# A change to a kernel

A Trainium2 kernel in raw Bass. Each change is traced through the code before it is run; then its result is given, and at the end why.

## The inputs

From the reference program:

~~~python
D_MODEL = 1024
BATCH = 1
SEQ = 128
DEPTH = 1
DEC_BATCH = 1
DEC_SEQ = 1024
PAST_LEN = 128
GRID_W = 64
D_MIX = D_MODEL
D_HY = D_MIX // 2
D_ML = D_MIX - D_HY
ML_HEADS = 4
ML_HD = D_ML // ML_HEADS
CHUNK = 128
HY_BANDS = 16
HY_EMB = 2 * HY_BANDS + 1
HY_FFN = 64
HY_DECAY_TARGET = 1e-2
HY_FAST_DECAY_PCT = 0.3
HY_SLOW_DECAY_PCT = 1.5
HY_MIN_DECAY = math.log(HY_DECAY_TARGET) / HY_SLOW_DECAY_PCT
HY_MAX_DECAY = math.log(HY_DECAY_TARGET) / HY_FAST_DECAY_PCT
D_FF = 2816
N_GATES = 4 * ML_HEADS
N_IN = 3 * D_HY + 4 * D_ML + N_GATES
N_MOD = 6 * D_MODEL
EPS = 1e-6
F32 = jnp.float32
kernel_name = 'hyena_mlstm_prefix_diffusion_step'
~~~

The reference program's inputs, by name, type and shape:

~~~text
x_prompt: float32 [1, 128, 1024]
x_sample: float32 [1, 1024, 1024]
state_mlstm_C: float32 [1, 1, 2, 4, 128, 128]
state_mlstm_n: float32 [1, 1, 2, 4, 128]
state_mlstm_m: float32 [1, 1, 2, 4]
c: float32 [1, 1024]
c_ctx: float32 [1024]
ada_w: float32 [1, 1024, 6144]
ada_b: float32 [1, 6144]
norm_mix_w: float32 [1, 1024]
w_in: float32 [1, 1024, 3600]
b_gate: float32 [1, 16]
hy_conv_w: float32 [1, 3, 1536]
hy_conv_b: float32 [1, 1536]
hy_filt_w1: float32 [1, 33, 64]
hy_filt_b1: float32 [1, 64]
hy_filt_w2: float32 [1, 64, 64]
hy_filt_b2: float32 [1, 64]
hy_filt_w3: float32 [1, 64, 64]
hy_filt_b3: float32 [1, 64]
hy_filt_w4: float32 [1, 64, 1024]
hy_freq: float32 [1, 64]
hy_bias: float32 [1, 512]
ml_conv_w: float32 [1, 3, 1024]
ml_conv_b: float32 [1, 1024]
ml_norm_w: float32 [1, 512]
w_out: float32 [1, 1024, 1024]
norm_ffn_w: float32 [1, 1024]
ffn_w_up: float32 [1, 1024, 5632]
ffn_conv_w: float32 [1, 3, 3, 5632]
ffn_conv_b: float32 [1, 5632]
ffn_w_down: float32 [1, 2816, 1024]
final_norm_w: float32 [1024]
~~~

## The kernel

This version passes the check below. Parts that the changes do not touch are left out, as marked.

~~~python
import math
from contextlib import ExitStack
import numpy as np
import concourse.bass as bass
from concourse import mybir
F32 = mybir.dt.float32
F32R = mybir.dt.float32r
ALU = mybir.AluOpType
ACT = mybir.ActivationFunctionType
P = 128
D = 1024
KD = D // P
# ... lines 13 to 16 left out
DH = 512
CH = DH // P
HEADS, HD = 4, 128
DFF = 2816
JF = DFF // P
QOFF, KOFF, VOFF, OOFF, GOFF = 3 * DH, 4 * DH, 5 * DH, 6 * DH, 7 * DH
W_IN_UNITS = [DH, DH + 256, 2 * DH, 2 * DH + 256, 0, 256] + [QOFF + 256 * i for i in range(8)]
EPS = 1e-6
UNIT = 2048
NT = T // P
ROWS = 64
PA = {}
at = 0
for name, n in (("ada_b", 48), ("norm_mix_w", 8), ("norm_ffn_w", 8), ("final_norm_w", 8),
                ("hy_conv_b", 12), ("hy_bias", 4), ("ml_conv_b", 8), ("ml_norm_w", 4)):
    PA[name] = at
# ... lines 33 to 42 left out
    step = np.arange(n, dtype=np.float32) / np.float32(n - 1)
# ... lines 44 to 55 left out
def constants():
# ... lines 57 to 80 left out
    tt = np.arange(P)[:, None]
# ... lines 82 to 88 left out
    ident = np.eye(P)
# ... lines 90 to 102 left out
class Chain:
    def __init__(self, eng, sem):
        self.eng, self.sem, self.n = eng, sem, 0
    def do(self, ins):
        self.n += 1
        ins.then_inc(self.sem, 1)
        self.eng.wait_ge(self.sem, self.n)
class WeightRing:
    def __init__(self, nc, ph, mem, used_at, ahead=0, first=0):
        self.nc, self.mem, self.ahead, self.first = nc, mem, ahead, first
# ... lines 113 to 124 left out
    def load(self, sp, u, src, view=None):
# ... lines 126 to 129 left out
    def split_hi(self, act, u, n=UNIT):
# ... lines 131 to 133 left out
        self.nc.scalar.activation(self.hi(u)[:, 0:n], self.raw(u)[:, 0:n], ACT.Copy).then_inc(self.hi_done, 1)
# ... lines 135 to 141 left out
def load_w_in(sp, ring, io, u, at):
    c0 = W_IN_UNITS[u]
    ring.load(sp, at, io["w_in"][0, :, c0:c0 + 256].rearrange("(k p) c -> p k c", p=P), lambda r: cols(r, 256))
def load_forward(sp, ring, io, u, at=0):
# ... lines 146 to 151 left out
def load_w_out(sp, ring, io, u, at=0):
    ring.load(sp, at + u, io["w_out"][0, :, 256 * u:256 * u + 256].rearrange("(k p) c -> p k c", p=P), lambda r: cols(r, 256))
def cols(u, width):
    return u.rearrange("p (k c) -> p k c", c=width)
def product(nc, banks, w_hi, w_lo, x_hi, x_lo, chunks, first=True, last=True):
    ins = None
    for n, k in enumerate(chunks):
        wh, wl = w_hi(k), w_lo(k)
        begin, end = first and n == 0, last and n == len(chunks) - 1
        for i, out in enumerate(banks):
            ins = nc.tensor.matmul(out, wh, x_hi(k, i), start=begin, stop=False)
        for i, out in enumerate(banks):
            ins = nc.tensor.matmul(out, wh, x_lo(k, i), start=False, stop=False)
        for i, out in enumerate(banks):
            ins = nc.tensor.matmul(out, wl, x_hi(k, i), start=False, stop=end)
# ... lines 167 to 186 left out
    def sb(self, name, shape, dt=F32, side="left"):
        return self.ctx.enter_context(self.nc.sbuf_tensor(f"{self.name}_{name}", shape, dt, side=side))
    def sem(self, name):
        self.sems.append(self.sem_ctx.enter_context(self.nc.semaphore(f"{self.name}_{name}")))
        return self.sems[-1]
# ... lines 192 to 196 left out
        self.nc, self.io = nc, io
# ... lines 198 to 240 left out
FULL = 6
# ... lines 242 to 244 left out
def project_and_hyena(nc, io, mem, dram, x, h_hi, h_lo, stage, first_memory):
# ... lines 246 to 268 left out
    with Phase(nc, "proj") as ph:
        ps, par = mem["psum"], mem["par"]
# ... lines 271 to 321 left out
        NQ = QOFF // P
        units = W_IN_UNITS
        items = []
        for u, c0 in enumerate(units):
# ... lines 326 to 401 left out
        def constant_raw(h):
            if h == 0:
                return mem["w_raw"][:, 1, 0:4 * P]
            return mem["w_raw"][:, 1, UNIT // 2 * ((h - 1) % 2):UNIT // 2 * ((h - 1) % 2) + UNIT // 2]
        def constant_width(h):
            return 4 * P if h == 0 else UNIT // 2
        def constant_loads(h):
            return 1 if h == 0 else 2 + (h - 1) // 2
        INVERSE = ((1, 2 * P), (0, UNIT), (1, UNIT), (0, UNIT), (1, UNIT))
        blk = ph.block()
        @blk.sync
        def _(sp):
# ... lines 414 to 418 left out
            def store(n):
# ... lines 420 to 422 left out
                if k == "tokens":
                    sp.wait_ge(evac, count(n, "tokens", "gates"))
                    c0 = units[u]
                    name, off = ("v", c0 - VOFF) if c0 < OOFF else ("o", c0 - OOFF)
# ... lines 427 to 437 left out
                dst = dram[k][b % CH]
                sp.dma_start(dst[:, 0:LS], src[:, 0:LS]).then_inc(sem, 16)
                sp.dma_start(dst[:, LS:T], src[:, PROMPT]).then_inc(sem, 16)
            def load_spectrum(kt):
                if kt < 0:
                    sp.wait_ge(gated, CH)
# ... lines 444 to 462 left out
            def load_y(g):
# ... lines 464 to 470 left out
                p, c = (g - 1) // CH, (g - 1) % CH
# ... lines 472 to 486 left out
            for n in range(len(items)):
                u = items[n][2]
                if n == first_item(u):
                    if u + 2 < len(units):
                        weights_ready(sp, u + 1 if u else 0)
                        c0 = units[u + 2]
                        sp.dma_start(cols(raw(u + 2), 256), io["w_in"][0, :, c0:c0 + 256].rearrange("(k p) c -> p k c", p=P))\
# ... lines 494 to 542 left out
                if n == 31:
# ... lines 544 to 546 left out
                    for i in range(2):
                        sp.dma_start(cols(mem["w_raw"][:, i, :], 256), io["w_out"][0, :, 256 * i:256 * i + 256]
# ... lines 549 to 552 left out
            sp.wait_ge(y_out, 16 * CH)
# ... lines 554 to 593 left out
        def _(pe):
            def norm_chunk(n):
# ... lines 596 to 598 left out
                for i, t in enumerate(GROUPS[g]):
                    last = nc.tensor.transpose(ps[:, 6 + n % 2, i * P:(i + 1) * P], x[:, t, k * P:(k + 1) * P], mem["ident"][:])
# ... lines 601 to 606 left out
            def weights(n):
                u, c = items[n][2], P * (items[n][1] % 2)
                wh, wl = cols(mem["w_hi"][:, u % 2, :], 256), cols(mem["w_lo"][:, u % 2, :], 256)
# ... lines 610 to 624 left out
            def turn(c):
# ... lines 626 to 628 left out
                for j in range(8):
                    s0 = (j // 4) + 256 * (j % 4)
                    last = nc.tensor.transpose(ps[:, 6 + j // 4, (j % 4) * P:(j % 4 + 1) * P], hv_stage(c)[:, s0:s0 + 255:2],
                                               mem["ident"][:])
                last.then_inc(v_turned, 1)
            def turn_prompt(c):
                pe.wait_ge(v_lo_done, 2 * c + 1)
                nc.tensor.transpose(ps[:, 6, 0:P], hv_stage(c)[:, PROMPT], mem["ident"][:]).then_inc(v_turned, 1)
            def sums(h):
                pe.wait_ge(c_lo_done, h + 1)
                if h == 0:
                    pe.wait_ge(v_lo_done, 2 * CH)
# ... lines 641 to 648 left out
            def transform_back(g):
                pe.wait_ge(y_lo_done, g + 1)
                pe.wait_ge(i_lo_done, 1 if g == 0 else 3 if g <= CH else 5)
                if g == 0:
                    pe.wait_ge(read, 9)
                elif g >= 2:
                    if g - 2 <= CH:
                        pe.wait_ge(kept, g - 1)
                    else:
                        pe.wait_ge(finished, g - 2 - CH)
                if g == 0:
                    yh, yl = (a[:].rearrange("p (t c) -> p t c", c=DH) for a in (y_hi, y_lo))
                    for c in range(CH):
# ... lines 662 to 683 left out
            for n in range(2, len(items)):
# ... lines 685 to 697 left out
                wh, wl = cols(mem["w_hi"][:, u % 2, :], 256), cols(mem["w_lo"][:, u % 2, :], 256)
# ... lines 699 to 706 left out
        def taps_of(n):
            b = items[n][1]
            w, bias, width, j = ("hy_conv_w", "hy_conv_b", 12, b) if b < NQ else ("ml_conv_w", "ml_conv_b", 8, b - NQ)
            return [par[:, PA[w] + width * t + j:PA[w] + width * t + j + 1] for t in range(3)], par[:, PA[bias] + j:PA[bias] + j + 1]
        @blk.scalar
        def _(act):
            def split_unit_hi(u):
                if u >= 2:
                    act.wait_ge(loaded, 16 * (u - 1))
                nc.scalar.activation(mem["w_hi"][:, u % 2, :], raw(u), ACT.Copy).then_inc(w_hi_done, 1)
            for n in range(CHUNKS):
                g, k = n // KD, n % KD
                act.wait_ge(full_done, n + 1)
                nc.scalar.activation(columns(h_hi[:, k, :], g), chunk(n), ACT.Copy).then_inc(hi_done, 1)
# ... lines 721 to 723 left out
            nc.scalar.activation(gh[:], gw[:], ACT.Copy).then_inc(gw_hi, 1)
            act.wait_ge(turned, CHUNKS)
            def split_constants_hi(h):
# ... lines 727 to 730 left out
                nc.scalar.activation(c_hi[:, 0:n], constant_raw(h), ACT.Copy).then_inc(c_hi_done, 1)
            def split_inverse_hi(e):
# ... lines 733 to 736 left out
                elif e >= 2:
                    act.wait_ge(back, 1 if e == 2 else 1 + CH)
                slot, n = INVERSE[e]
                nc.scalar.activation(i_hi[:, slot, 0:n], mem["w_raw"][:, 1, 0:n], ACT.Copy).then_inc(i_hi_done, 1)
            def split_y_hi(g):
# ... lines 742 to 744 left out
                nc.scalar.activation(y_hi[:], y_raw[:], ACT.Copy).then_inc(y_hi_done, 1)
            def convolution(n, i):
                what, j = part_at(n, i)
                if what in ("turn", "turn_prompt"):
                    step = 2 * j + (what == "turn_prompt")
                    act.wait_ge(v_turned, step + 1)
                    cut = slice(j * P, (j + 1) * P)
                    if what == "turn":
                        src = ps[:, 6:8, :].rearrange("p b (t c) -> p (b t) c", c=P)
                        nc.scalar.activation(v_hi[:, 0:8, cut], src, ACT.Copy).then_inc(v_hi_done, 1)
                    else:
                        nc.scalar.activation(v_hi[:, 8, cut], ps[:, 6, 0:P], ACT.Copy).then_inc(v_hi_done, 1)
                        if j == CH - 1:
# ... lines 758 to 760 left out
                elif what == "sums":
# ... lines 762 to 766 left out
                    nc.scalar.activation(vs[:, 2 * (j % 2) + 1, :], ps[:, 7, :], ACT.Copy).then_inc(odd, 1)
                    if j < 7:
                        split_constants_hi(j + 2)
                elif what == "back":
                    act.wait_ge(back, j + 1)
                    if j == 0:
                        nc.scalar.activation(conv_p[:], ps[:, 6, :], ACT.Copy).then_inc(kept, 1)
                    elif j <= CH:
                        nc.scalar.activation(even[:, j - 1, :], ps[:, 6 + j % 2, :], ACT.Copy).then_inc(kept, 1)
                    if 1 <= j < 2 * CH:
                        split_y_hi(j + 1)
                    if j == CH:
# ... lines 779 to 790 left out
            for n in range(len(items)):
# ... lines 792 to 803 left out
                if k == "gates":
                    out = product_at(n)
                    nc.scalar.activation(mem["gates"][:, 0:LS], out[:, 0:LS], ACT.Identity, bias=gb[:, 0:1])
                    nc.scalar.activation(mem["gates"][:, LS:T], out[:, PROMPT], ACT.Identity, bias=gb[:, 0:1]).then_inc(evac, 1)
                elif k == "tokens":
                    wait_stage_free(act, n)
                    slot = ps[:, 3 * (n % 2):3 * (n % 2) + 3, 0:256]
                    nc.scalar.activation(stage_of(n)[:, 0:768].rearrange("p (t c) -> p t c", c=256), slot,
                                         ACT.Copy if units[u] < OOFF else ACT.Sigmoid).then_inc(evac, 1)
                else:
                    w, bias = taps_of(n)
                    if k != "x1":
                        wait_stage_free(act, n)
                    nc.scalar.activation(target(n), product_at(n), ACT.Identity, scale=w[1], bias=bias).then_inc(center_done, 1)
# ... lines 818 to 824 left out
            nc.scalar.activation(mem["w_hi"][:, 0, :], mem["w_raw"][:, 0, :], ACT.Copy).then_inc(w_out_hi, 1)
        @blk.vector
        def _(dve):
# ... lines 828 to 834 left out
            for n in range(CHUNKS):
# ... lines 836 to 841 left out
                for a, z, j in parts:
                    ins = nc.vector.tensor_scalar(full[:, n % FULL, a:z], ps[:, 6 + n % 2, a:z], mem["gain_mix"][:, k, j:j + 1],
                                                  mem["mod"][:, k, j:j + 1], ALU.mult, ALU.add)
                ins.then_inc(full_done, 1)
# ... lines 846 to 914 left out
            def finish(c):
                gain, gain_p = mem["filter_gain"][:, c:c + 1], mem["filter_gain"][:, CH + c:CH + c + 1]
                dve.wait_ge(v_in, 32 * (c + 1))
                step.do(nc.vector.tensor_scalar_mul(value[:], value[:], par[:, PA["hy_bias"] + c:PA["hy_bias"] + c + 1]))
                dve.wait_ge(kept, 1 + CH)
# ... lines 920 to 922 left out
                dve.wait_ge(back, 2 + CH + c)
                step.do(stt(out=value[:, 1:LS:2], in0=ps[:, 6 + (1 + CH + c) % 2, :], scalar=gain, in1=value[:, 1:LS:2],
                            op0=ALU.mult, op1=ALU.add))
                tt(x0[:], value[:], x0[:], ALU.mult).then_inc(finished, 1)
            def convolution(n, i):
                what, j = part_at(n, i)
                if what in ("turn", "turn_prompt"):
                    dve.wait_ge(v_hi_done, 2 * j + 1 + (what == "turn_prompt"))
                    cut = slice(j * P, (j + 1) * P)
# ... lines 932 to 943 left out
                elif what == "back":
                    if 1 <= j < 2 * CH:
                        split_y_lo(j + 1)
                    if j == CH:
                        split_inverse_lo(3)
                    if j > CH:
                        finish(j - 1 - CH)
# ... lines 951 to 961 left out
            for n in range(len(items)):
# ... lines 963 to 977 left out
                if k == "hv":
                    dve.wait_ge(conved, c)
                    tt(out, out, x1[:, items[n][1] - 2 * CH, :], ALU.mult).then_inc(gated, 1)
                convolution(n, 2)
TWO_PI_PARTS = (6.28125, 0.0019350051879882812, 3.019916050561733e-07)
ROUND = 12582912.0
# ... lines 984 to 997 stand in the diff
        vec = mem["par"][:, PA["filter_vec"]:PA["filter_vec"] + 4]
        h = ph.sb("h", [P, FW])
# ... lines 1000 to 1008 left out
        absum = ph.sb("absum", [P, 2, DH])
        norm = ph.sb("norm", [P, 2 * CH])
# ... lines 1011 to 1018 left out
        ada_in = [ph.sem(f"ada_in{i}") for i in range(RING)]
        forward_in = [ph.sem(f"forward_in{i}") for i in range(2)]
        forward_hi = ph.sem("forward_hi")
        forward_lo = ph.sem("forward_lo")
        par_t = ph.sem("params_transposed")
# ... lines 1024 to 1031 stand in the diff
        w4_done = ph.sem("w4_sums_done")
        w4_split = ph.sem("w4_split")
        h_split = ph.sem("h_split")
# ... lines 1035 to 1039 left out
        sized = ph.sem("sizes_done")
        accumulated = ph.sem("sizes_accumulated")
        norm_mm = ph.sem("norm_product")
# ... lines 1043 to 1048 stand in the diff
            small.append((io[n].rearrange("l (b p) -> (l b) p", p=P), PA[n], io[n].shape[1] // P))
        small.append((io["final_norm_w"].rearrange("(b p) -> b p", p=P), PA["final_norm_w"], 8))
        conv = [(io["hy_conv_w"].rearrange("l j (b p) -> (l j b) p", p=P), 0, 36),
# ... lines 1052 to 1054 left out
        ffn_bias = io["ffn_conv_b"].rearrange("l (b p) -> (l b) p", p=P)
        filt = [(io[n], 76 + i) for i, n in enumerate(("hy_filt_b1", "hy_filt_b2", "hy_filt_b3", "hy_freq"))]
        layer_w = [(io[f"hy_filt_w{i + 1}"][0], i, 33 if i == 0 else 64) for i in range(3)]
# ... lines 1058 to 1064 stand in the diff
            if j == NT - 1:
                return 0, slice(DH, FW)
            s0 = (j // 4) + 256 * (j % 4)
            half = s0 // DH
            return half, slice(s0 - DH * half, s0 - DH * half + 255, 2)
# ... lines 1070 to 1073 left out
        def _(sp):
            sp.dma_start(mem["ident"][:], io["k_ident"]).then_inc(ident_in, 16)
            sp.dma_start(h[:], io["k_z"]).then_inc(mlp_in, 16)
            sp.wait_ge(wide_zero, 1)
            for src, i, n in layer_w:
                for half in range(2):
                    at_ = 64 * half
                    sp.dma_start(wide[at_:at_ + n, i, at_:at_ + 64], src).then_inc(mlp_in, 16)
            loads = [(rows[r:r + n, 0, :], src) for src, r, n in small]
            for i in range(4):
                n = FROWS if i < 3 else 66
                loads.append((rows[0:n, 2 + i, :], ffn_taps[FROWS * i:FROWS * i + n, :]))
            loads.append((rows[66:110, 5, :], ffn_bias))
# ... lines 1087 to 1095 stand in the diff
                if p == 2:
                    sp.wait_ge(zeroed, 1)
                    for dst, src in loads:
                        sp.dma_start(dst, src).then_inc(rows_in, 16)
            sp.dma_start(forward_raw(0), io["k_prompt"]).then_inc(forward_in[0], 16)
            sp.dma_start(forward_raw(1), io["k_fwd"][0]).then_inc(forward_in[1], 16)
        @blk.gpsimd
# ... lines 1103 to 1108 stand in the diff
            nc.gpsimd.tensor_tensor(w4_pm[:, 1, :], a, b, ALU.subtract).then_inc(w4_done, 1)
            pool.wait_ge(w4_split, 1)
            nc.gpsimd.tensor_tensor(w4_lo, w4_pm[:], w4_hi.bitcast(F32), ALU.subtract).then_inc(w4_split, 1)
# ... lines 1112 to 1121 left out
        def _(pe):
# ... lines 1123 to 1125 left out
                        pe.wait_ge(sin_done, 2 * layer - 1 + i)
                    nc.tensor.matmul(ps[:, i, 0:PIECE], wide[:, layer, :], h[:, i * PIECE:(i + 1) * PIECE],
                                     start=True, stop=True).then_inc(mm, 1)
# ... lines 1129 to 1151 stand in the diff
            pe.wait_ge(zeroed, 1)
            turn_rows(1)
            pe.wait_ge(mlp_in, 16 * n_mlp)
# ... lines 1155 to 1167 left out
            for j in range(NT):
                if j >= 2:
                    pe.wait_ge(tapped, 2 * (j - 1))
                half, at_ = positions_of(j)
# ... lines 1172 to 1187 stand in the diff
        def _(act):
            act.wait_ge(zeroed, 1)
            first = [(rows[r:r + n, 1, :], src) for src, r, n in conv]
            first += [(rows[r:r + 1, 1, at_:at_ + 64], src) for src, r in filt for at_ in (0, 64)]
# ... lines 1192 to 1194 left out
                act.dma_start(decay[:, j, :], io["k_decay"][j]).then_inc(decay_in[j], 16)
            act.wait_ge(par_c, 1)
# ... lines 1197 to 1207 stand in the diff
                    act.wait_ge(arg_done, 2 * layer + i + 1)
                    nc.scalar.activation(h[:, at_], arg[:, at_], ACT.Sin).then_inc(sin_done, 1)
                if layer == 1:
                    act.wait_ge(w4_done, 2)
                    nc.scalar.activation(w4_hi, w4_pm[:], ACT.Copy).then_inc(w4_split, 1)
# ... lines 1213 to 1219 stand in the diff
                if j >= 2:
                    act.wait_ge(accumulated, j - 1)
# ... lines 1222 to 1229 stand in the diff
                nc.scalar.activation(mem["w_hi"][:, u, 0:n], forward_raw(u), ACT.Copy).then_inc(forward_hi, 1)
        def mlp_argument(dve, step, layer):
# ... lines 1232 to 1241 left out
        def _(dve):
# ... lines 1243 to 1245 left out
            nc.vector.tensor_copy(par[:, 128:256], ps[:, 4, 0:P]).then_inc(par_c, 1)
# ... lines 1247 to 1250 left out
            nc.vector.tensor_copy(par[:, 0:P], ps[:, 5, 0:P]).then_inc(par_c, 1)
            fp = par[:, 256:256 + 4 * FROWS].rearrange("p (i r) -> p i r", r=FROWS)
# ... lines 1253 to 1257 left out
            def accumulate(j):
                first, second = size[:, j % 2, 0, :], size[:, j % 2, 1, :]
                dve.wait_ge(sized, j + 1)
                if j in (0, 8):
                    tt(absum[:, j // 8], first, second, ALU.max).then_inc(accumulated, 1)
                else:
# ... lines 1264 to 1271 stand in the diff
                    dve.wait_ge(k_lo_done, j - 1)
                    dve.wait_ge(sized, j - 1)
# ... lines 1274 to 1281 left out
                    nc.vector.tensor_copy(second, first).then_inc(edge, 1)
                    dve.wait_ge(edge, 2 * (j // 8) + 2)
                if j:
# ... lines 1285 to 1296 stand in the diff
                        out=mem[dst][:, :, j], in0=mod[:, blk_at:blk_at + 8, j], scalar=1.0,
                        in1=par[:, PA[w]:PA[w] + 8], op0=ALU.add, op1=ALU.mult))
            dve.wait_ge(forward_lo, 2)
def transform_products(nc, pe, mem, ring, x_hi, x_lo, two, full, prompt_read, row_done, banks_read):
    ps = mem["psum"]
# ... lines 1302 to 1327 left out
def filter_spectra(nc, io, mem, dram, x_hi, x_lo, norm):
    with Phase(nc, "kt") as ph:
# ... lines 1330 to 1337 left out
        norm.semaphores(ph)
# ... lines 1339 to 1341 left out
        ps = mem["psum"]
        blk = ph.block()
        @blk.sync
        def _(sp):
            for u in range(2, 5):
                load_forward(sp, ring, io, u)
                norm.load(sp, u - 2)
# ... lines 1349 to 1370 left out
        def _(act):
            for kt in range(4):
# ... lines 1373 to 1378 left out
                nc.scalar.activation(spec[:, kt % 2, 1:4:2, :], ps[:, b + 1:b + 4:2, :], ACT.Copy).then_inc(odd, 1)
                if kt >= 2:
                    norm.take_root(act, kt - 2)
                if kt >= 1:
                    norm.squares(act, kt - 1)
            norm.take_root(act, 2)
        @blk.vector
        def _(dve):
# ... lines 1387 to 1390 left out
            for kt in range(4):
# ... lines 1392 to 1397 left out
                if kt >= 2:
                    norm.scale(dve, kt - 2)
                if kt >= 1:
                    norm.mean(dve, kt - 1)
            norm.scale(dve, 2)
def combine(nc, ps, b, spec, done):
    tt = nc.vector.tensor_tensor
# ... lines 1405 to 1409 left out
G_SRC, G_INTER, G_FLOOR, G_STATE = range(4)
def gate_rows(nc, io, mem, dram, col, wcb, mrow, q, k, kn, v, work, C):
    ps = mem["psum"]
    gates = mem["gates"]
    with Phase(nc, "rows") as ph:
# ... lines 1415 to 1479 left out
        def _(act):
            step = Chain(act, act_step)
            step.do(nc.scalar.activation(f, gates[ROWS:P, :], ACT.Copy))
# ... lines 1483 to 1487 left out
            for c in range(NT + 3):
# ... lines 1489 to 1496 left out
                nc.scalar.activation(dst, src, ACT.Copy).then_inc(copied, 1)
            nc.scalar.activation(mem["w_hi"][:, 1, :], mem["w_raw"][:, 1, :], ACT.Copy).then_inc(w_out_hi, 1)
# ... lines 1499 to 1507 left out
        def _(dve):
# ... lines 1509 to 1520 left out
            F_, B_ = slice(0, 32), slice(32, 64)
# ... lines 1522 to 1526 left out
            for rows, init in ((slice(0, LS), True), (slice(LS, T), False)):
# ... lines 1528 to 1541 left out
            def spread(a):
                return a.unsqueeze(2).broadcast_to([ROWS, NT, P])
# ... lines 1544 to 1550 left out
            for i in range(5):
                dve.wait_ge(tr, i + 1)
                c0, n = 2 * i, min(4, 18 - 4 * i)
                step.do(nc.vector.tensor_copy(col[:, c0:c0 + n // 2, :, :].rearrange("p c g r -> p (c g r)"), ps[:, i, 0:n * P]))
# ... lines 1555 to 1557 left out
        def _(pe):
            pe.wait_ge(k_in, 16)
            for c in range(NT + 3):
# ... lines 1561 to 1564 left out
                if c == NT + 2:
                    nc.tensor.transpose(ps[:, 6 + c % 2, 0:8], n_rows[:], mem["ident"][0:8, 0:8]).then_inc(turned, 1)
                    continue
                for h in range(HEADS):
                    src = k[:, h, c * P:(c + 1) * P] if c < NT else c_rows[:, 4 * (c - NT) + h, :]
                    ins = nc.tensor.transpose(ps[:, 6 + c % 2, h * P:(h + 1) * P], src, mem["ident"][:])
                ins.then_inc(turned, 1)
            pe.wait_ge(act_step, 9)
            for c in range(NT):
                for j, r in enumerate((r1, r2)):
                    n = 2 * c + j
                    ins = nc.tensor.transpose(ps[:, n // 4, (n % 4) * P:(n % 4 + 1) * P], r[:, c * P:(c + 1) * P], mem["ident"][:])
                    if n % 4 == 3 or n == 17:
                        ins.then_inc(tr, 1)
            for r in range(8):
                ins = nc.tensor.matmul(ps[:, 5, r * NT:(r + 1) * NT], sel[:, r, :], wc[:], start=True, stop=True)
            ins.then_inc(tr, 1)
# ... lines 1582 to 1586 left out
def phase_mlstm(nc, io, mem, dram):
    HC = HEADS
    with Phase(nc, "mlstm") as outer:
# ... lines 1590 to 1592 left out
        mem.update(mask=outer.sb("mask", [P, 2, P]))
# ... lines 1594 to 1598 left out
        C = outer.sb("C", [P, 2, 8, HD + 1])
# ... lines 1600 to 1603 left out
def chunk_scan(nc, mem, dram, q, k, kn, v, hacc, C, col, wcb, sum_sq):
    ps = mem["psum"]
# ... lines 1606 to 1615 left out
        last = [i for i in ups if i < n and units[i][0] == d and units[i][2] == s]
        return updates_before(last[-1]) + 1 if last else 0
    with Phase(nc, "scan") as ph:
# ... lines 1619 to 1640 left out
        B_S, B_N, B_C = 0, 2, 6
# ... lines 1642 to 1647 left out
        def _(sp):
            for n in range(N):
# ... lines 1650 to 1653 left out
                for i in range(2):
                    src = dram["scan_rows"][i:i + 1, HC * d:HC * d + HC, c * P:(c + 1) * P]
                    sp.dma_start(spread[:, n % RB, i], src.broadcast_to([P, HC, P])).then_inc(rows_in[n % RB], 16)
        @blk.tensor
        def _(pe):
            def scores(n):
                d, c, s, up = units[n]
                tok = slice(c * P, (c + 1) * P)
                if n >= 2:
                    pe.wait_ge(prob_done, n - 1)
                for h in range(HC):
                    ins = nc.tensor.matmul(heads(B_S + n % 2)[:, h, :], k[:, h, tok], q[:, h, tok], start=True, stop=True)
                ins.then_inc(score, 1)
            scores(0)
            for n in range(N):
# ... lines 1669 to 1678 left out
                for h in range(HC):
                    nc.tensor.matmul(wide(num, h), prob[:, n % 2, h, :], v[:, c, h, :], start=True, stop=False)
                    ins = nc.tensor.matmul(wide(num, h), qw[:, n % 2, h, :], C[:, s, 4 * d + h, :], start=False, stop=True)
                ins.then_inc(num_done, 1)
                if up:
# ... lines 1684 to 1687 left out
                    for h in range(HC):
                        ins = nc.tensor.matmul(wide(B_C, h), kn[:, c, h, :], wv[:, j % 2, h, :], start=True, stop=True)
                    ins.then_inc(state_mm, 1)
        @blk.gpsimd
        def _(pool):
            def masked(n):
# ... lines 1694 to 1697 left out
                nc.gpsimd.tensor_tensor(top[:, n % 2], spread[:, n % RB, 0],
                                        mem["mask"][:, d, :].unsqueeze(1).broadcast_to([P, HC, P]), ALU.add).then_inc(top_done, 1)
# ... lines 1700 to 1702 left out
            for n in range(N):
# ... lines 1704 to 1710 left out
                if up:
# ... lines 1712 to 1714 left out
                    w = col[:, c, G_STATE, 32 * d:32 * d + HC].unsqueeze(2).broadcast_to([P, HC, E])
                    nc.gpsimd.tensor_tensor(wv[:, j % 2], v[:, c], w, ALU.mult).then_inc(wv_done, 1)
        @blk.scalar
        def _(act):
# ... lines 1719 to 1727 left out
            for n in range(N):
# ... lines 1729 to 1732 left out
                for h in range(HC):
                    r = 32 * d + h
                    ins = nc.scalar.activation(dec[:, n % 2, h, :], top[:, n % 2, h, :], ACT.Exp, scale=-1.0,
                                               bias=col[:, c, G_SRC, r:r + 1])
                ins.then_inc(dec_done, 1)
# ... lines 1738 to 1742 left out
        def _(dve):
# ... lines 1744 to 1753 left out
            for n in range(N):
                d, c, s, up = units[n]
                rows = slice(32 * d, 32 * d + HC)
# ... lines 1757 to 1759 left out
                if up:
                    j, r0 = updates_before(n), 4 * d
                    dve.wait_ge(state_mm, j + 1)
                    for h in range(HC):
                        ins = stt(out=C[:, s, r0 + h, :], in0=C[:, s, r0 + h, :], scalar=wcb[:, r0 + h, c:c + 1],
                                  in1=wide(B_C, h), op0=ALU.mult, op1=ALU.add)
                    ins.then_inc(state_done, 1)
# ... lines 1767 to 1773 left out
                for h in range(HC):
                    ins = stt(out=hacc[:, c, h, :], in0=wide(num, h)[:, 0:HD], scalar=dn[:, h:h + 1], in1=hacc[:, c, h, :],
                              op0=ALU.mult, op1=ALU.add)
                ins.then_inc(out_done, 1)
                dve.wait_ge(out_done, n + 1)
def mlstm_output(nc, io, mem, dram, hacc, C, stage, ss):
    ps = mem["psum"]
    HC = HEADS
    with Phase(nc, "mout") as ph:
# ... lines 1783 to 1797 left out
        def _(sp):
# ... lines 1799 to 1804 left out
            for t in range(0, NT, 3):
                sp.wait_ge(cp, t + 3)
                at_ = slice(t * P, (t + 3) * P)
                sp.dma_start(dram["y"].rearrange("k p t -> p k t")[:, CH:KD, at_], stage[:, :, at_]).then_inc(stored, 16)
            sp.wait_ge(stored, 80)
        @blk.tensor
        def _(pe):
            for i in range(2):
                for h in range(HC):
                    ins = nc.tensor.transpose(ps[:, 4 + i, h * P:(h + 1) * P], C[:, 0, 4 * i + h, 0:HD], mem["ident"][:])
            nc.tensor.transpose(ps[0:8, 6, 0:P], C[:, 0, :, HD], mem["ident"][:]).then_inc(c_tr, 1)
            for t in range(NT):
# ... lines 1817 to 1819 left out
                for h in range(HC):
                    ins = nc.tensor.transpose(ps[:, t % 4, h * P:(h + 1) * P], hacc[:, t, h, :], mem["ident"][:])
                ins.then_inc(tr, 1)
        @blk.scalar
        def _(act):
            act.wait_ge(c_tr, 1)
            for i in range(2):
                nc.scalar.activation(c_out[:, 4 * i:4 * i + 4, :].rearrange("p h d -> p (h d)"), ps[:, 4 + i, :], ACT.Copy)\
                  .then_inc(c_cp, 1)
            nc.scalar.activation(n_out[:], ps[0:8, 6, 0:P], ACT.Copy).then_inc(c_cp, 1)
            act.wait_ge(mean, 1)
            nc.scalar.activation(ss[:], ss[:], ACT.Sqrt).then_inc(root, 1)
            w0 = PA["ml_norm_w"]
            for t in range(NT):
                act.wait_ge(tr, t + 1)
                for h in range(HC):
                    ins = nc.scalar.activation(stage[:, h, t * P:(t + 1) * P], ps[:, t % 4, h * P:(h + 1) * P], ACT.Copy,
                                               scale=mem["par"][:, w0 + h:w0 + h + 1])
                ins.then_inc(cp, 1)
        @blk.vector
        def _(dve):
# ... lines 1841 to 1845 left out
            for t in range(NT):
                step.do(tt(hacc[:, t], hacc[:, t], ss[:, t, :].unsqueeze(2).broadcast_to([P, HC, HD]), ALU.mult))
                dve.wait_ge(o_in[t // 3], 16)
                tt(hacc[:, t], hacc[:, t], o[:, t], ALU.mult).then_inc(gated, 1)
GRID_W = 64
GRID_H = LS // GRID_W
# ... lines 1852 to 1875 left out
def ffn_norm(nc, mem, x, mean_sq, h_hi, h_lo):
    AFFINE_ON_DVE, LO_ON_DVE = (1, 5, 7), (2, 6)
    ps = mem["psum"]
    with Phase(nc, "norm2") as ph:
# ... lines 1880 to 1901 left out
        def affine(eng, k):
            if k >= 3:
                wait_lo(eng, k - 3)
            for j, (a, b) in enumerate(((0, LS), (LS, T))):
                src, dst = normed[:, k % 2, a:b], full[:, k % 3, a:b]
                gain, shift = mem["gain_ffn"][:, k, j:j + 1], mem["mod"][:, 24 + k, j:j + 1]
                if maker(k) == "act":
                    ins = nc.scalar.activation(dst, src, ACT.Identity, scale=gain, bias=shift)
                else:
                    ins = nc.vector.tensor_scalar(dst, src, gain, shift, ALU.mult, ALU.add)
            ins.then_inc(full_by[maker(k)], 1)
# ... lines 1913 to 1924 left out
        def _(act):
            nc.scalar.activation(root[:], mean_sq[:], ACT.Sqrt).then_inc(root_done, 1)
            for k in range(KD):
# ... lines 1928 to 1931 left out
                nc.scalar.activation(h_hi[:, k, :], full[:, k % 3, :], ACT.Copy).then_inc(hi_done, 1)
# ... lines 1933 to 1938 left out
        def _(dve):
# ... lines 1940 to 1942 left out
            for t in range(NT):
                nc.vector.tensor_scalar_mul(diag[:, t, :], mem["ident"][:], rstd[:, t:t + 1]).then_inc(diag_done, 1)
# ... lines 1945 to 1956 left out
def output_projection(nc, io, mem, dram, x, mean_sq):
    ps = mem["psum"]
    with Phase(nc, "oproj") as ph:
# ... lines 1960 to 1974 left out
        sums = ph.sem("token_sums")
# ... lines 1976 to 1993 left out
        def _(act):
            for k in range(KD):
                act.wait_ge(y_in[k % 4], 16 * (k // 4 + 1))
                nc.scalar.activation(y_hi[:, k, :], y[:, k % 4, :], ACT.Copy).then_inc(hi, 1)
            for n in range(2 * NT):
                t, half = n // 2, n % 2
                act.wait_ge(x_turned, n + 1)
                nc.scalar.activation(x[:, 4 * half:4 * half + 4, t * P:(t + 1) * P],
                                     ps[:, 6 + half, :].rearrange("p (k t) -> p k t", t=P), ACT.Copy).then_inc(x_done, 1)
# ... lines 2003 to 2024 left out
        def _(dve):
# ... lines 2026 to 2029 left out
            for n in range(KD):
                dve.wait_ge(full, n + 1)
                add_gated(nc, slot_banks(ps, n), x[:, n, :], mem["mod"][:, 16 + n, :]).then_inc(added, 1)
# ... lines 2033 to 2072 left out
def feed_forward(nc, io, mem, x, h_hi, h_lo):
    ps, par = mem["psum"], mem["par"]
# ... lines 2075 to 2081 left out
    with Phase(nc, "mlp") as ph:
# ... lines 2083 to 2121 left out
        def load(sp, u):
# ... lines 2123 to 2129 left out
            else:
                c0 = 256 * i + (DFF if kind == "v" else 0)
# ... lines 2132 to 2136 left out
        def split_hi(act, u):
# ... lines 2138 to 2142 left out
            nc.scalar.activation(w_hi[:, u % 2, :], w_raw, ACT.Copy).then_inc(w_hi_done, 1)
# ... lines 2144 to 2155 left out
        def weight(i, loc, t):
            at_ = PA["ffn_conv_w"] + 2 * JF * t + block_of(i, loc)
            return par[:, at_:at_ + 1]
        def bias(i, loc):
            at_ = PA["ffn_conv_b"] + block_of(i, loc)
# ... lines 2161 to 2188 left out
        def _(act):
# ... lines 2190 to 2205 left out
            def gated_hi(i, j):
# ... lines 2207 to 2211 left out
                nc.scalar.activation(gated_pair(i, j)[0], acc_a[:, j, :], ACT.Copy).then_inc(g_hi_done, 1)
# ... lines 2213 to 2234 left out
        def _(dve):
            stt = nc.vector.scalar_tensor_tensor
            steps = [0]
            def tap(i, loc, acc, t, before):
# ... lines 2239 to 2241 left out
                r0, r1, c0, c1 = max(0, -dy), GRID_H - max(0, dy), max(0, -dx), GRID_W - max(0, dx)
# ... lines 2243 to 2247 left out
                ins = stt(out=out, in0=image(up_at)[:, r0 + dy:r1 + dy, c0 + dx:c1 + dx], scalar=weight(i, loc, t), in1=out,
                          op0=ALU.mult, op1=ALU.add)
                if t == TAPS - 1:
                    ins.then_inc(conv_done, 1)
                    return None
                ins.then_inc(tap_done, 1)
# ... lines 2254 to 2263 left out
            def down_add(m):
# ... lines 2265 to 2268 left out
                for a, z, j in parts:
                    out = x[:, cb, BW * b + a:BW * b + z]
                    ins = stt(out=out, in0=src[:, a:z], scalar=gate[:, j:j + 1], in1=out, op0=ALU.mult, op1=ALU.add)
                ins.then_inc(added, 1)
# ... lines 2273 to 2343 left out
def final_norm(nc, io, mem, x):
    ps = mem["psum"]
    with Phase(nc, "final") as ph:
# ... lines 2347 to 2368 left out
        def _(sp):
            sp.dma_start(w[:], io["final_norm_w"].rearrange("(o c) -> o c", o=1).broadcast_to([P, D])).then_inc(w_in, 16)
# ... lines 2371 to 2413 left out
def build(nc, io):
    with ExitStack() as ctx:
        def sb(name, shape, dt=F32):
            return ctx.enter_context(nc.sbuf_tensor(name, shape, dt))
        mem = {"psum": ctx.enter_context(nc.psum_tensor("psum", [P, 8, 512], F32)),
               "par": sb("par", [P, NPAR]), "mod": sb("mod", [P, 48, 2]),
               "gain_mix": sb("gain_mix", [P, KD, 2]), "gain_ffn": sb("gain_ffn", [P, KD, 2]),
               "ident": sb("ident", [P, P]), "ones": sb("ones", [P, P]),
               "filter_gain": sb("filter_gain", [P, 2 * CH]),
               "w_raw": sb("w_raw", [P, 2, UNIT]), "w_hi": sb("w_hi", [P, 2, UNIT], F32R),
# ... lines 2424 to 2433 left out
        with Phase(nc, "front") as front:
            with Phase(nc, "head") as head:
# ... lines 2436 to 2441 left out
                with Phase(nc, "rownorm") as ph:
                    norm = RowNorm(nc, io, ph)
# ... lines 2444 to 2456 left out
    io = {n: nc.dram_tensor(n, a.shape, F32, kind="ExternalInput").ap() for n, a in arrays.items()}
    for n, shape in OUTS:
        io[n] = nc.dram_tensor(n, shape, F32, kind="ExternalOutput").ap()
# ... lines 2460 to 2462 left out
~~~

## The check

Each version is built for the chip and then run in the instruction-level simulator with its race detector on. The run must end, and the outputs must be finite and agree with the reference within bounds. A version can fail by a data race, a semaphore race, a deadlock, NaN or inf, wrong values, a read of memory that it has not written, or a refusal by the build. The simulator fills memory that was never written with NaN and refuses most reads of bytes that still belong to an earlier tile.

## Change 1, to the kernel above

~~~diff
--- before.py
+++ after.py
@@ -984,14 +984,14 @@
 FW = DH + LP
 def modulation_and_taps(nc, io, mem, k_hi, k_lo):
     PARTS, AW, RING = 24, 512, 3
-    HK = KD // 2
+    SIDES = 4
     BLOCKS = 6 * KD
     PIECE = FW // 2
     with Phase(nc, "filt") as ph:
         rows = ph.sb("rows", [P, 6, P])
         cond = ph.sb("cond", [P, KD, 2])
         ada = ph.sb("ada", [P, RING, UNIT])
-        part_rows = ph.sb("part_rows", [2, 2, AW])
+        part_rows = ph.sb("part_rows", [P, 2, AW])
         wide = ph.sb("layer_w", [P, 3, P])
         w4 = ph.sb("w4", [P, 2 * DH])
         w4_pm = ph.sb("w4_pm", [P, 2, DH])
@@ -1024,8 +1024,10 @@
         par_c = ph.sem("params_copied")
         cond_ready = ph.sem("conditions_ready")
         part_done = ph.sem("part_done")
-        part_copied = ph.sem("part_copied")
+        group_copied = ph.sem("group_copied")
         mod_turned = ph.sem("mod_transposed")
+        mod_done = ph.sem("mod_done")
+        rows_clear = ph.sem("part_rows_clear")
         mm = ph.sem("mlp_product")
         arg_done = ph.sem("arg_done")
         sin_done = ph.sem("sin_done")
@@ -1043,6 +1045,9 @@
         step_sem = ph.sem("dve_step")
         ps, par = mem["psum"], mem["par"]
         ADA_BANK = 6
+        mod = mem["mod"]
+        def mod_bank(g):
+            return 5 if g == 1 else 4
         row_place = {1: (4, 0), 0: (5, 0), 2: (5, 1), 3: (5, 2), 4: (5, 3), 5: (4, 1)}
         small = [(io["ada_b"].rearrange("l (b p) -> (l b) p", p=P), PA["ada_b"], 48)]
         for n in ("norm_mix_w", "norm_ffn_w", "hy_conv_b", "hy_bias", "ml_conv_b", "ml_norm_w"):
@@ -1058,7 +1063,7 @@
         n_rows = len(small) + 5
         n_rows1 = len(conv) + 2 * len(filt)
         n_mlp = 1 + 2 * len(layer_w)
-        sizes = [1, 2, 2] + [2] * (NT - 1) + [3]
+        sizes = [1, 2, 2] + [1] * (NT - 1) + [11]
         part_at = [range(sum(sizes[:i]), sum(sizes[:i + 1])) for i in range(len(sizes))]
         assert sum(sizes) == PARTS
         def positions_of(j):
@@ -1087,9 +1092,8 @@
             for p in range(PARTS):
                 if p >= RING:
                     sp.wait_ge(part_done, p - RING + 1)
-                r0, c0 = HK * P * (p % 2), AW * (p // 2)
-                sp.dma_start(cols(ada[:, p % RING, :], AW), io["ada_w"][0, r0:r0 + HK * P, c0:c0 + AW]
-                             .rearrange("(k p) c -> p k c", p=P)).then_inc(ada_in[p % RING], 16)
+                r0, c0 = P * (p % KD), UNIT * (p // KD)
+                sp.dma_start(ada[:, p % RING, :], io["ada_w"][0, r0:r0 + P, c0:c0 + UNIT]).then_inc(ada_in[p % RING], 16)
                 if p == 0:
                     for half in range(2):
                         sp.dma_start(w4[64 * half:64 * half + 64, :], io["hy_filt_w4"][0]).then_inc(w4_in, 16)
@@ -1103,6 +1107,7 @@
         def _(pool):
             nc.gpsimd.memset(wide[:], 0.0).then_inc(wide_zero, 1)
             nc.gpsimd.memset(rows[:], 0.0).then_inc(zeroed, 1)
+            nc.gpsimd.memset(part_rows[:], 0.0).then_inc(rows_clear, 1)
             pool.wait_ge(w4_in, 32)
             a, b = w4[:, 0:DH], w4[:, DH:2 * DH]
             nc.gpsimd.tensor_tensor(w4_pm[:, 0, :], a, b, ALU.add).then_inc(w4_done, 1)
@@ -1129,23 +1134,25 @@
             def turn_rows(i):
                 bank, at_ = row_place[i]
                 nc.tensor.transpose(ps[:, bank, at_ * P:(at_ + 1) * P], rows[:, i, :], mem["ident"][:]).then_inc(par_t, 1)
-            def turn_part(q):
-                pe.wait_ge(part_copied, q + 1)
-                if q == 0:
+            def turn_group(g):
+                pe.wait_ge(group_copied, SIDES * (g + 1))
+                if g == 0:
                     pe.wait_ge(par_c, 4)
+                if g >= 2:
+                    pe.wait_ge(mod_done, g - 1)
                 for b in range(4):
-                    last = nc.tensor.transpose(ps[:, 5, 8 * q + 2 * b:8 * q + 2 * b + 2], part_rows[:, q % 2, b * P:(b + 1) * P],
-                                               mem["ident"][0:2, 0:2])
+                    last = nc.tensor.transpose(ps[:, mod_bank(g), b * P:(b + 1) * P], part_rows[:, g % 2, b * P:(b + 1) * P],
+                                               mem["ident"][:])
                 last.then_inc(mod_turned, 1)
             def ada_parts(group):
                 for p in part_at[group]:
+                    g, k = p // KD, p % KD
                     pe.wait_ge(ada_in[p % RING], 16 * (p // RING + 1))
-                    q = p // 2
-                    if p % 2 == 0 and q >= 2:
-                        pe.wait_ge(part_copied, q - 1)
-                    for k in range(HK * (p % 2), HK * (p % 2) + HK):
-                        last = nc.tensor.matmul(ps[0:2, ADA_BANK + q % 2, :], cond[:, k, :], cols(ada[:, p % RING, :], AW)[:, k % HK, :],
-                                                start=(k == 0), stop=(k == KD - 1))
+                    if k == 0 and g >= 2:
+                        pe.wait_ge(group_copied, SIDES * (g - 1))
+                    for side in range(SIDES):
+                        last = nc.tensor.matmul(ps[32 * side:32 * side + 2, ADA_BANK + g % 2, :], cond[:, k, :],
+                                                ada[:, p % RING, side * AW:(side + 1) * AW], start=(k == 0), stop=(k == KD - 1))
                     last.then_inc(part_done, 1)
             pe.wait_ge(ident_in, 16)
             pe.wait_ge(rows1_in, 16 * n_rows1)
@@ -1172,16 +1179,17 @@
                 on = slice(64 * half, 64 * half + 64)
                 product(nc, [ps[:, 2 * (j % 2) + i, :] for i in range(2)], lambda k: h_hi[on, at_], lambda k: h_lo[on, at_],
                         lambda k, i: w4_hi[on, i, :], lambda k, i: w4_lo[on, i, :], range(1)).then_inc(product_done, 1)
+                if j == 6:
+                    turn_group(0)
                 if j >= 1:
-                    turn_part(j - 1)
                     ada_parts(2 + j)
             ada_parts(2 + NT)
-            for q in range(NT - 1, PARTS // 2):
-                turn_part(q)
+            for g in range(1, PARTS // KD):
+                turn_group(g)
             pe.wait_ge(accumulated, NT)
             for j in range(2):
                 for c in range(CH):
-                    last = nc.tensor.matmul(ps[:, 4, CH * j + c:CH * j + c + 1], absum[:, j, c * P:(c + 1) * P],
+                    last = nc.tensor.matmul(ps[:, 0, CH * j + c:CH * j + c + 1], absum[:, j, c * P:(c + 1) * P],
                                             mem["ones"][:, 0:1], start=True, stop=True)
             last.then_inc(norm_mm, 1)
         @blk.scalar
@@ -1197,11 +1205,14 @@
             c0 = PA["cond"]
             nc.scalar.activation(cond[:], par[:, c0:c0 + 16].rearrange("p (j k) -> p k j", j=2), ACT.Silu)\
               .then_inc(cond_ready, 1)
-            def copy_part(q):
-                act.wait_ge(part_done, 2 * q + 2)
-                if q >= 2:
-                    act.wait_ge(mod_turned, q - 1)
-                nc.scalar.activation(part_rows[:, q % 2, :], ps[0:2, ADA_BANK + q % 2, :], ACT.Copy).then_inc(part_copied, 1)
+            def copy_group(g):
+                act.wait_ge(part_done, KD * (g + 1))
+                act.wait_ge(rows_clear, 1)
+                if g >= 2:
+                    act.wait_ge(mod_turned, g - 1)
+                for side in range(SIDES):
+                    on = slice(32 * side, 32 * side + 2)
+                    nc.scalar.activation(part_rows[on, g % 2, :], ps[on, ADA_BANK + g % 2, :], ACT.Copy).then_inc(group_copied, 1)
             for layer in range(3):
                 for i in range(2):
                     at_ = slice(i * PIECE, (i + 1) * PIECE)
@@ -1213,7 +1224,8 @@
             act.wait_ge(sin_done, 6)
             nc.scalar.activation(h_hi[:], h[:], ACT.Copy).then_inc(h_split, 1)
             for j in range(NT):
-                copy_part(j)
+                if j == 5:
+                    copy_group(0)
                 act.wait_ge(tapped, 2 * j + 2)
                 act.wait_ge(edge, 2 * (1 + j // 8))
                 nc.scalar.activation(k_hi[:, :, j, :], summed[:, j % 2], ACT.Copy).then_inc(k_hi_done, 1)
@@ -1222,8 +1234,8 @@
                 nc.scalar.activation(size[:, j % 2], summed[:, j % 2], ACT.Abs).then_inc(sized, 1)
                 if j + 2 < NT:
                     act.dma_start(decay[:, j % 2, :], io["k_decay"][j + 2]).then_inc(decay_in[j % 2], 16)
-            for q in range(NT, PARTS // 2):
-                copy_part(q)
+            for g in range(1, PARTS // KD):
+                copy_group(g)
             for u in range(2):
                 act.wait_ge(forward_in[u], 16)
                 n = forward_width(u)
@@ -1264,8 +1276,19 @@
                     step.do(tt(largest[:], first, second, ALU.max))
                     dve.wait_ge(accumulated, j)
                     tt(absum[:, 0], absum[:, 0], largest[:], ALU.add).then_inc(accumulated, 1)
+            def modulation(g):
+                dve.wait_ge(mod_turned, g + 1)
+                at_ = slice(16 * g, 16 * g + 16)
+                out = mod[:, at_, :].rearrange("p (s b) j -> p s b j", s=SIDES)
+                src = ps[:, mod_bank(g), :].rearrange("p (b s j) -> p s b j", s=SIDES, j=32)[:, :, :, 0:2]
+                bias = par[:, PA["ada_b"]:PA["ada_b"] + BLOCKS][:, at_].rearrange("p (s b) -> p s b", s=SIDES)
+                for j in range(2):
+                    ins = tt(out[:, :, :, j], src[:, :, :, j], bias, ALU.add)
+                ins.then_inc(mod_done, 1)
             for j in range(NT):
                 i, bank = j % 2, 2 * (j % 2)
+                if j == 7:
+                    modulation(0)
                 dve.wait_ge(product_done, j + 1)
                 dve.wait_ge(decay_in[i], 16 * (j // 2 + 1))
                 if j >= 2:
@@ -1285,12 +1308,11 @@
                     accumulate(j - 1)
             accumulate(NT - 1)
             dve.wait_ge(norm_mm, 1)
-            step.do(nc.vector.tensor_copy(norm[:], ps[:, 4, 0:2 * CH]))
+            step.do(nc.vector.tensor_copy(norm[:], ps[:, 0, 0:2 * CH]))
             step.do(nc.vector.reciprocal(mem["filter_gain"][:], norm[:]))
-            dve.wait_ge(mod_turned, PARTS // 2)
-            mod = mem["mod"]
-            step.do(tt(mod[:], ps[:, 5, 0:2 * BLOCKS].rearrange("p (b j) -> p b j", j=2),
-                       par[:, PA["ada_b"]:PA["ada_b"] + BLOCKS].unsqueeze(2).broadcast_to([P, BLOCKS, 2]), ALU.add))
+            for g in range(1, PARTS // KD):
+                modulation(g)
+            dve.wait_ge(mod_done, PARTS // KD)
             for dst, w, blk_at in (("gain_mix", "norm_mix_w", 8), ("gain_ffn", "norm_ffn_w", 32)):
                 for j in range(2):
                     step.do(nc.vector.scalar_tensor_tensor(
~~~

### Trace

1. Hunks in order.
- H1: `HK` goes, `SIDES = 4`; `part_rows` grows from [2, 2, 512] to [128, 2, 512], same bytes per partition.
- H2: `part_copied` becomes `group_copied`; new `mod_done`, `rows_clear`.
- H3: `mod_bank(g)`: banks 4, 5, 4 for g = 0, 1, 2.
- H4: `sizes` = [1, 2, 2] + [1]*(NT-1) + [11].
- H5: each `ada` load is 128 rows × 2048 columns of `ada_w`.
- H6: Pool zeroes `part_rows`, increments `rows_clear`.
- H7: `turn_group` (four 128×128 transposes); `ada_parts` with four matmuls at PSUM partitions 0, 32, 64, 96 of bank 6 + g % 2.
- H8: `turn_group(0)` at j == 6, groups 1 and 2 after the loop; norm product moves from bank 4 to bank 0.
- H9, H10, H11: `copy_group`, at j == 5 and after the loop.
- H12, H13: `modulation(g)` on VectorE at j == 7 and at the end; `norm` reads bank 0.

2. Counts. The old sizes give 5 + 2(NT-1) + 3 = 24, so NT = 9. New: 5 + 8 + 11 = 24. Groups: [0], [1,2], [3,4]; j = 1 gives part 5, j = 3 part 7, j = 4 part 8, j = 8 part 12; the last group holds 13 to 23. With g = p // 8, columns 2048g..2048g+2047, c0 max 4096 + 2048 = 6144, and rows 128k match `cond[:, k, :]`. The ring waits on `part_done` and `ada_in` are unchanged, one increment per part.

3. Accumulation. Four groups share one bank, each with `start=(k == 0)`. The Trainium skill, "PSUM — Partial Sum Buffer", states that a first matmul clears the written-bits only over the bank and the quadrants it writes, and that groups in different quadrants of one bank are independent. Sides sit at partitions 0, 32, 64, 96, one quadrant each, M = 2, N = 512. No other matmul shown in this phase writes banks 6 or 7. All four share row tile 0 (K = 128), so the row-tile collision rule does not apply. The Trainium skill, "TensorE: Matmul & The Clock Gate", allows column positions 0/32/64/96 taken from the output's start partition; it also notes an xbus bug for quadrant 3 and measures both 3-column and 4×4 packings. Whether the builder accepts an fp32 output at partition 96 is not shown.

4. Banks 6 and 7. Bank 6 is written by parts 0–7, read by `copy_group(0)` after `part_done` ≥ 8, rewritten at part 16 behind `group_copied` ≥ 4. Bank 7 holds parts 8–15, read after `part_done` ≥ 16, while TensorE writes bank 6. `copy_group(2)` waits on 24. `group_copied` comes from ScalarE alone, four per group: 4, 8, 12 match `SIDES * (g + 1)`.

5. `part_rows`. The transposes read all 128 partitions; the memset fills them. ScalarE waits on `rows_clear` before its first write, and TensorE waits on `group_copied`, which follows. Slot 0 is rewritten by `copy_group(2)` behind `mod_turned` ≥ 1. Source and destination of each copy start on the same partition, a multiple of 32. The Pool neighbours of the memset touch other tensors.

6. Banks 4 and 5 as transpose targets. `turn_group(0)` waits on `par_c` ≥ 4, the guard the old code used for bank 5. The copy `par[:, 128:256]` from bank 4 increments `par_c` earlier than the bank 5 copies. `row_place` puts row 5 at bank 4, columns 128–255; lines 1247–1257, which show whether its copy is among the four increments, are left out. Those VectorE copies precede the j loop, and TensorE at j = 6 has waited on `tapped` ≥ 10, given by later VectorE work, so they have completed either way. Bank 5 at g = 1 follows on the same queue. Bank 4 again at g = 2 waits on `mod_done` ≥ 1, carried by the second add of `modulation(0)`; VectorE is a strict FIFO, so the first add is covered. While g = 2 writes bank 4, VectorE may read bank 5 only.

7. Deadlock in the loop? ScalarE at j = 5 needs `part_done` ≥ 8, given at TensorE j = 3, which needs `tapped` ≥ 4. TensorE j = 6 needs `group_copied` ≥ 4, reached once ScalarE has passed j = 4 (`tapped` ≥ 10, from VectorE j = 4). VectorE j = 7 needs `mod_turned` ≥ 1, given at TensorE j = 6, ahead of the j = 7 wait `tapped` ≥ 12, itself from VectorE j = 5. No cycle. The sync queue issues `loads` at p == 2, before its first ring wait.

8. Deadlock at the tail? TensorE: parts 13–23, then `turn_group(1)` needs `group_copied` 8; ScalarE gets there after j = 8, needing `tapped` 18, `accumulated` 7 and `part_done` 16, all available. `turn_group(2)` needs 12 and `mod_done` 1, given at j = 7. Then `accumulated` ≥ 9 was given before VectorE's wait on `norm_mm`. `modulation(1)` and `(2)` come after `norm_mm`, and nothing on TensorE needs `mod_done` above 1.

9. Bank 0 for the norm product. The last writer is `product` at j = 8 (banks 0, 1), read by VectorE in trip 8. `accumulate(8)` waits on `sized` ≥ 9, which ScalarE gives after `tapped` ≥ 18; TensorE waits on `accumulated` ≥ 9. The readers of bank 0 have finished. Each single matmul has `start=True`, so only bits are cleared and columns 0–7 keep their data. VectorE reads after `norm_mm`. The move also spares bank 4, which holds group 2 until `modulation(2)`.

10. Layout. `part_rows[32s + j, slot, c]` is condition j of column 2048g + 512s + c. Transpose b puts it at `ps[p, bank, 128b + 32s + j]` for c = 128b + p, that is block 16g + 4s + b. `src` reads "(b s j)" with b = 512/128 = 4 as p s b j; `out` and `bias` split 16 blocks as "(s b)". Indices agree; for g = 1, s = 2, b = 3 the block is 27, column 2048 + 1024 + 384 = 27 × 128. Each add has one PSUM input and shape [128, 4, 4].

11. Same-engine read of `mod`. The old `step.do` is replaced by `dve.wait_ge(mod_done, 3)` before the gain computation; `mod_done` reaches 3, each increment on the last add of its group, and the two adds write disjoint elements. The gains read blocks 8–15 and 32–39, both j, all complete by then.

12. Weighing. No race, cycle or index fault follows from the printed lines. The riskiest new access is the rewrite of bank 4 by `turn_group(2)`, closed by `pe.wait_ge(mod_done, g - 1)`, with the norm product in bank 0 closed by `pe.wait_ge(accumulated, NT)`. The residual risk is a build refusal of the matmul output at partition 96. The forecast is a pass.

Verdict before the run: it passes the check (chance of passing: 77 in 100).

### Result

The version passed the check.

## Why change 1 passed

A near version failed with a data race:

~~~text
PsumBankConflict: PSUM bank conflict (core 0): PE WRITE(psum) and the earlier PE WRITE(psum) both use PSUM bank 5, partitions 0-31, and nothing orders them: the earlier instruction is PE instruction #98 and engine PE is only synchronized with PE instructions through #74. PSUM collision: two Tensor Engine matmuls from different row tiles (stationary operands at SBUF partitions 0 and 32, tiling mode 32x128) write the same PSUM bank quadrant (partitions 0-127 and 0-127) without ordering. The PE array runs different row tiles of one tiling mode concurrently; on trn2 this is NRT error 1004 (PSUM_COLLISION) at 4 or more fp32 columns per matmul and silently wrong sums at 1-2 columns.
[cut]
~~~

From that version to this one (the hunks that bear on the fault; 2 others are left out):

~~~diff
--- before.py
+++ after.py
@@ -1027,4 +1027,6 @@
         group_copied = ph.sem("group_copied")
         mod_turned = ph.sem("mod_transposed")
+        mod_done = ph.sem("mod_done")
+        rows_clear = ph.sem("part_rows_clear")
         mm = ph.sem("mlp_product")
         arg_done = ph.sem("arg_done")
@@ -1044,4 +1046,7 @@
         ps, par = mem["psum"], mem["par"]
         ADA_BANK = 6
+        mod = mem["mod"]
+        def mod_bank(g):
+            return 5 if g == 1 else 4
         row_place = {1: (4, 0), 0: (5, 0), 2: (5, 1), 3: (5, 2), 4: (5, 3), 5: (4, 1)}
         small = [(io["ada_b"].rearrange("l (b p) -> (l b) p", p=P), PA["ada_b"], 48)]
@@ -1103,4 +1108,5 @@
             nc.gpsimd.memset(wide[:], 0.0).then_inc(wide_zero, 1)
             nc.gpsimd.memset(rows[:], 0.0).then_inc(zeroed, 1)
+            nc.gpsimd.memset(part_rows[:], 0.0).then_inc(rows_clear, 1)
             pool.wait_ge(w4_in, 32)
             a, b = w4[:, 0:DH], w4[:, DH:2 * DH]
@@ -1133,10 +1139,9 @@
                 if g == 0:
                     pe.wait_ge(par_c, 4)
-                for side in range(SIDES):
-                    on = slice(32 * side, 32 * side + 2)
-                    for b in range(4):
-                        at_ = 2 * (16 * g + 4 * side + b)
-                        last = nc.tensor.transpose(ps[:, 5, at_:at_ + 2], part_rows[on, g % 2, b * P:(b + 1) * P],
-                                                   mem["ident"][on, on])
+                if g >= 2:
+                    pe.wait_ge(mod_done, g - 1)
+                for b in range(4):
+                    last = nc.tensor.transpose(ps[:, mod_bank(g), b * P:(b + 1) * P], part_rows[:, g % 2, b * P:(b + 1) * P],
+                                               mem["ident"][:])
                 last.then_inc(mod_turned, 1)
             def ada_parts(group):
@@ -1203,4 +1208,5 @@
             def copy_group(g):
                 act.wait_ge(part_done, KD * (g + 1))
+                act.wait_ge(rows_clear, 1)
                 if g >= 2:
                     act.wait_ge(mod_turned, g - 1)
@@ -1271,6 +1277,17 @@
                     dve.wait_ge(accumulated, j)
                     tt(absum[:, 0], absum[:, 0], largest[:], ALU.add).then_inc(accumulated, 1)
+            def modulation(g):
+                dve.wait_ge(mod_turned, g + 1)
+                at_ = slice(16 * g, 16 * g + 16)
+                out = mod[:, at_, :].rearrange("p (s b) j -> p s b j", s=SIDES)
+                src = ps[:, mod_bank(g), :].rearrange("p (b s j) -> p s b j", s=SIDES, j=32)[:, :, :, 0:2]
+                bias = par[:, PA["ada_b"]:PA["ada_b"] + BLOCKS][:, at_].rearrange("p (s b) -> p s b", s=SIDES)
+                for j in range(2):
+                    ins = tt(out[:, :, :, j], src[:, :, :, j], bias, ALU.add)
+                ins.then_inc(mod_done, 1)
             for j in range(NT):
                 i, bank = j % 2, 2 * (j % 2)
+                if j == 7:
+                    modulation(0)
                 dve.wait_ge(product_done, j + 1)
                 dve.wait_ge(decay_in[i], 16 * (j // 2 + 1))
~~~

The weak place is `turn_group`. `copy_group` leaves its row pairs starting at partitions 0, 32, 64 and 96 of `part_rows`. The near version transposed each pair alone, `part_rows[on, g % 2, b * P:(b + 1) * P]` with `mem["ident"][on, on]`, all into `ps[:, 5, at_:at_ + 2]` with no wait between sides. The message names bank 5 and stationary operands at partitions 0 and 32, which are the starts of side 0 and side 1 in `on = slice(32 * side, 32 * side + 2)`.

The rule is in the message and in the Trainium skill, "PSUM — Partial Sum Buffer", which agree: TensorE writes from different row tiles of one tiling mode into one bank and quadrant need software ordering. At 2 columns both give silently wrong sums; not run on a chip. The original kernel was safe because every `turn_part` transpose read partitions 0 to 1, one row tile.

This version transposes `part_rows[:, g % 2, b * P:(b + 1) * P]` with `mem["ident"][:]`: 128 partitions, one row tile. That reads 120 partitions no copy writes, covered by the memset and `act.wait_ge(rows_clear, 1)`. Each group now fills 4 × 128 = 512 columns, a whole bank, so bank 4 is reused behind `pe.wait_ge(mod_done, g - 1)`. The simulator pass settles nothing about the chip.

The trace in hindsight. The forecast was right. Step 5 held the deciding fact, "The transposes read all 128 partitions", but the row-tile rule was tested only on the `ada_parts` matmuls in step 3, and step 12 ranked other risks first.

Step 6 is false in "VectorE may read bank 5 only": `modulation(1)` stands behind `dve.wait_ge(norm_mm, 1)`, whose product follows `turn_group(2)` on TensorE, so bank 5 is not read then. The error was harmless. Step 6 also calls lines 1247–1257 left out, but lines 1251 and 1252, with the first bank 5 copy, are printed; this too is harmless.

Steps 6, 7, 8 and 9 rested on left-out lines for the increments of `tapped`, step 6 also for `par_c`. The result settles that the build accepts the output at partition 96; behaviour on the chip is not run.

To carry over. When a change spreads rows over partitions 0, 32, 64 and 96, check the start partition and height of the operands of every TensorE instruction that shares a bank, transposes included. A full-height transpose avoids the row-tile collision but also reads the unused partitions, which this version zeroes first.
